# A change to a kernel

A Trainium2 kernel in raw Bass. Each change is traced through the code before it is run; then its result is given, and at the end why.

## The inputs

From the reference program:

~~~python
D_MODEL = 1024
BATCH = 1
SEQ = 512
DEPTH = 2
HEAD_DIM = 64
BLOCK = 128
EPS = 1e-6
NEG = -1e30
A_HEADS = 8
A_KV_HEADS = 2
IDX_HEADS = 8
IDX_DIM = 64
TOPK_MAX = 256
LRU_WIDTH = 512
LRU_BLOCKS = 8
CONV_WIDTH = 4
LRU_C = 8.0
C_HEADS = 8
Q_LORA = 256
KV_LORA = 128
QK_NOPE = 64
QK_ROPE = 32
V_DIM = 64
ROPE_THETA = 10000.0
D_HEADS = 8
D_KV_HEADS = 2
WINDOW = 128
N_BRANCH = 4
BRANCH_WIDTH = 512
N_ALIBI = A_HEADS + D_HEADS
D_FF = 2816
IN_SPLITS = (A_HEADS * HEAD_DIM, A_KV_HEADS * HEAD_DIM, A_KV_HEADS * HEAD_DIM,
             IDX_HEADS * IDX_DIM, IDX_DIM, IDX_HEADS,
             LRU_WIDTH, LRU_WIDTH,
             Q_LORA, KV_LORA + QK_ROPE,
             D_HEADS * HEAD_DIM, D_KV_HEADS * HEAD_DIM, D_KV_HEADS * HEAD_DIM,
             N_BRANCH * D_MODEL)
IN_WIDTH = sum(IN_SPLITS)
kernel_name = "hybrid_gated_dsa_rglru_mla_swa_macaron"
gather_rows = jax.vmap(lambda rows, idx: rows[idx])
~~~

The reference program's inputs, by name, type and shape:

~~~text
x: float32 [1, 512, 1024]
c: float32 [1, 1024]
w_ada: float32 [2, 1024, 9216]
b_ada: float32 [2, 9216]
norm_g: float32 [2, 6, 1024]
ffn1_w_in: float32 [2, 1024, 5632]
ffn1_w_out: float32 [2, 2816, 1024]
w_in: float32 [2, 1024, 7656]
conv_w: float32 [2, 4, 512]
conv_b: float32 [2, 512]
lru_wa: float32 [2, 8, 64, 64]
lru_ba: float32 [2, 512]
lru_wx: float32 [2, 8, 64, 64]
lru_bx: float32 [2, 512]
lru_lambda: float32 [2, 512]
mla_g_q: float32 [2, 256]
mla_g_kv: float32 [2, 128]
mla_w_uq: float32 [2, 256, 768]
mla_w_ukv: float32 [2, 128, 1024]
swa_sinks: float32 [2, 8]
w_branch: float32 [2, 4, 512, 1024]
w_out: float32 [2, 1024, 1024]
ffn2_w_in: float32 [2, 1024, 5632]
ffn2_w_out: float32 [2, 2816, 1024]
~~~

## The kernel

This version passes the check below. Parts that the changes do not touch are left out, as marked.

~~~python
from contextlib import ExitStack
import numpy as np
import concourse.bass as bass
from concourse import mybir
F32 = mybir.dt.float32
F32R = mybir.dt.float32r
ALU = mybir.AluOpType
ACT = mybir.ActivationFunctionType
AX_X = mybir.AxisListType.X
P = 128
DEPTH, D, T, FF = 2, 1024, 512, 2816
KD = D // P
TB = T // P
FT = FF // P
HEADS, HD = 8, 64
NOPE, ROPE = 64, 32
TOPK = min(256, T // 4)
NADA = 9
EPS = 1e-6
BIG = 1e30
A_SCALE = HD ** -0.5
C_SCALE = (NOPE + ROPE) ** -0.5
SLOPES = [2.0 ** (-8.0 * i / 16) for i in range(1, 17)]
SLOPE = {"D": SLOPES[:8], "A": SLOPES[8:]}
LRU_T = 512 // P
UNROLL = 4
RING, LEAD = 4, 3
# ... lines 28 to 33 left out
NPAR = _at
# ... lines 35 to 42 left out
S_SLOTS, PT_SLOTS = 4, 3
def mixer_schedule():
    def halves(units):
        for it in units:
# ... lines 47 to 49 left out
        queue = [(a, b, len(items), list(items)) for a, b, items in fills]
# ... lines 51 to 102 left out
MIXER = list(mixer_schedule())
# ... lines 104 to 109 left out
MIX_UNITS = [it for it in MIXER if it[0] in UNIT_KINDS]
# ... lines 111 to 118 left out
FFN_UNITS = 2 * FT + FT
U_FFN = (0, FFN_UNITS + len(MIX_UNITS))
U_MIX = FFN_UNITS
UNITS = 2 * FFN_UNITS + len(MIX_UNITS)
assert UNITS % RING == 0
# ... lines 124 to 130 stand in the diff
def ada_chunks(l, f):
    return ADA_FFN[f] - (2 if f == 1 and l == DEPTH - 1 else 0)
def ends(l, n):
    return l == DEPTH - 1 and n == 2
class Signal:
    def __init__(self, sem, per_layer, start=0):
# ... lines 137 to 143 stand in the diff
        def at(name, shape, dt, where):
            return nc.alloc_sbuf_tensor_at(name, shape, dt, offset=base + where)
        K = 1024
        x = at("x", [P, TB, D], F32, 0)
        hH = at("h_high", [P, KD, T], F32R, 16 * K)
        hL = at("h_low", [P, KD, T], F32R, 32 * K)
        raw = at("w_raw", [P, RING, 1024], F32, 48 * K)
        wH = at("w_high", [P, RING, 1024], F32R, 64 * K)
        wL = at("w_low", [P, RING, 1024], F32R, 80 * K)
        M0 = 96 * K
        fH = at("ffn_high", [P, FT, T], F32R, M0)
        fL = at("ffn_low", [P, FT, T], F32R, M0 + FT * 2 * K)
        Z0 = M0 + 88 * K
# ... lines 157 to 160 left out
        silu_c = at("silu_c", [P, D], F32, X0 + 8 * K)
# ... lines 162 to 174 stand in the diff
        hu = at("h_full", [P, 2, 2 * P], F32, X0 + 10 * K)
        yH = [at(f"y_high{i}", [P, 4, T], F32R, M0 + 16 * K * i) for i in range(2)]
# ... lines 177 to 224 left out
        ident = tiny("ident", P)
        ones = tiny("ones", P)
        parv = tiny("parv", NPAR + 1)
        mone = parv[:, NPAR:NPAR + 1]
        all_par = at("all_par", [P, DEPTH, NPAR], F32, C0 + marks["at"])
        marks["at"] += (4 * DEPTH * NPAR + 31) // 32 * 32
        mod = tiny("mod", NADA * KD)
        vecA = tiny("vec_scale", KD)
        vecC = tiny("vec_gate", KD)
        mod_sum = tiny("mod_sum", KD)
        ms = tiny("mean_sq", 8)
        rs = tiny("rstd_tok", 8)
        mhalf = tiny("minus_half", 8)
# ... lines 238 to 241 left out
        recip = tiny("recip", 8)
        skt = tiny("sink_tmp", 16)
        ssq0, ssq0e, ssq1, msy, rsy = (wi[:, TB * i:TB * (i + 1)] for i in range(5))
        sx = wi[:, 20:20 + 2 * TB]
        sxe, msx, rsx = wi[:, 28:28 + TB], rsum[:, 0:TB], rsum[:, TB:2 * TB]
# ... lines 247 to 251 left out
        bank = [ctx.enter_context(nc.psum_tensor(f"bank{i}", [P, T], F32)) for i in range(8)]
        def sig(name, per_layer, start=0):
            return Signal(ctx.enter_context(nc.semaphore(name)), per_layer, start)
        per_slot = UNITS // RING
        raw_full = [sig(f"raw_full{i}", 16 * per_slot) for i in range(RING)]
        hi_ready = [sig(f"hi_ready{i}", per_slot) for i in range(RING)]
        lo_ready = [sig(f"lo_ready{i}", per_slot, 1) for i in range(RING)]
        unit_done = [sig(f"unit_done{i}", per_slot, 1) for i in range(RING)]
        consts_in = sig("consts_in", 0)
        x_loaded = sig("x_loaded", 0)
        ada_full = [sig(f"ada_full{i}", 16 * NADA * 4) for i in range(2)]
        ada_used = sig("ada_used", 8 * NADA, 2)
        ada_start_in = [sig(f"ada_start_in{i}", 0) for i in range(ADA_GROUPS)]
        ada_free = sig("ada_free", 2)
        c_tanh = sig("c_tanh", 0)
        silu_ready = sig("silu_ready", 0)
        silu_saved = sig("silu_saved", 0)
        silu_in = sig("silu_in", C_IN)
# ... lines 270 to 274 left out
        NB = 3
        CN = 3
# ... lines 277 to 287 left out
        y_done = sig("y_done", (TB - 1) * NB)
        ssq1_ready = sig("ssq1_ready", TB * NB)
# ... lines 290 to 303 stand in the diff
        v_evicted = sig("v_evicted", V_USES, 2)
# ... lines 305 to 352 left out
        def split_high(eng, l, u, i=0):
            l, slot, n = use_of(l, u)
            eng.wait_ge(raw_full[slot].sem, raw_full[slot].at(l, 16 * (n + i + 1)))
            eng.wait_ge(unit_done[slot].sem, unit_done[slot].at(l, n + i))
            eng.activation(wH[:, slot], raw[:, slot], ACT.Copy).then_inc(hi_ready[slot].sem, 1)
        def split_low(eng, l, u, i=0):
            l, slot, n = use_of(l, u)
            eng.wait_ge(hi_ready[slot].sem, hi_ready[slot].at(l, n + i + 1))
            eng.tensor_tensor(wL[:, slot], raw[:, slot], wH[:, slot].bitcast(F32), ALU.subtract
                              ).then_inc(lo_ready[slot].sem, 1)
        def unit_ready(eng, l, u, i=0):
            l, slot, n = use_of(l, u)
            eng.wait_ge(lo_ready[slot].sem, lo_ready[slot].at(l, n + i + 1))
            return slot
# ... lines 367 to 369 left out
        def product(eng, o, slot, col, rows, rhs_h, rhs_l, first, last):
            a, b = wH[rows, slot, col:col + P], wL[rows, slot, col:col + P]
            eng.matmul(o, a, rhs_h, start=first, stop=False)
            eng.matmul(o, a, rhs_l, start=False, stop=False)
            return eng.matmul(o, b, rhs_h, start=False, stop=last)
        def token_product(eng, o, slot, kt, lhs_h, lhs_l, first, last):
            a, b = wH[:, slot, kt * T:(kt + 1) * T], wL[:, slot, kt * T:(kt + 1) * T]
            eng.matmul(o, lhs_h, a, start=first, stop=False)
# ... lines 378 to 385 stand in the diff
            else:
                wait_unit(eng, l, u_last)
        block = ctx.enter_context(nc.Block())
        @block.sync
# ... lines 390 to 407 stand in the diff
                    return
                sp.wait_ge(lo_ready[slot].sem, lo_ready[slot].at(ll, n + i))
                src = stream[bass.ds(l * UNITS + u + RING * i, 1)]
                sp.dma_start(raw[:, slot], src.rearrange("a p n -> p (a n)")).then_inc(raw_full[slot].sem, 16)
            def load_ada(s, src, l, n):
                sp.wait_ge(ada_used.sem, ada_used.at(l, n + s - 1))
                sp.dma_start(ada_raw[:, s % 2], src.rearrange("a b p n -> p (a b n)")).then_inc(
# ... lines 415 to 460 left out
        def _(pool):
# ... lines 462 to 490 stand in the diff
                        for pp in range(2):
                            pool.wait_ge(ffn_hi.sem, ffn_hi.at(l, f * FT + 2 * i + pp + 1))
                            m = bass.ds(2 * i + pp, 1)
                            pool.tensor_tensor(fL[:, m, :], act[:, pp:pp + 1, :], fH[:, m, :].bitcast(F32),
# ... lines 495 to 508 stand in the diff
            wait_unit(s, l, U_OF[it])
            s.activation(dst, bank_of(it)[:, :], ACT.Copy, scale=scale).then_inc(u_evicted.sem, 1)
        def merged_high(s, l, m0):
            for m in (m0, m0 + 1):
                s.wait_ge(merged_ready.sem, merged_ready.at(l, m + 1))
                s.activation(mH[:, m], merged[:, m], ACT.Copy).then_inc(mhi_ready.sem, 1)
# ... lines 515 to 683 left out
        def _(s):
            def gain_evict(l, n, b):
                s.wait_ge(gain_psum.sem, gain_psum.at(l, n + 1))
                s.activation(gain[:, 0:T], bank[b][:, :], ACT.Copy)
                s.activation(gain[:, T:D], bank[b + 1][:, :], ACT.Copy).then_inc(gain_ready.sem, 1)
            def squares_0(l, n, u):
                wait_unit(s, l, u)
                for tb in range(TB):
                    if tb > 1:
                        s.drain()
                    s.activation(junk[:, tb % 2], bank[4 + tb][:, :], ACT.Square, accum_out=ssq0[:, tb:tb + 1]
                                 ).then_inc(ssq0_ready.sem, 1)
# ... lines 696 to 741 stand in the diff
                        for pp in range(2):
# ... lines 743 to 745 left out
                            wait_unit(s, l, u0 + 2 * pp, i)
# ... lines 747 to 756 left out
                    if f == 0:
                        s.wait_ge(sp_in.sem, sp_in.at(l, 1))
                        s.activation(lt[1][:, :], lt[0][:, :], ACT.Exp, scale=-1.0).then_inc(sp_exp.sem, 1)
                    n = 2 * f
                    for q in range(FT - LEAD):
                        split_high(s, l, u0 + 2 * FT + q + LEAD)
                        if q == 3:
# ... lines 764 to 775 stand in the diff
        def lru_parameters(v, l):
            lam = parv[:, PAR["lam"]:PAR["lam"] + LRU_T]
# ... lines 778 to 956 left out
        def vector_attention(v, l, st):
# ... lines 958 to 985 left out
            if blk is not None:
# ... lines 987 to 989 left out
                v.tensor_tensor(yL[i][:, :, cols], bank[7][:, :].rearrange("p (t n) -> p t n", t=4),
                                yH[i][:, :, cols].bitcast(F32), ALU.subtract).then_inc(ylo_ready.sem, 1)
        @block.vector
        def _(v):
            def diagonal(dst, col):
                return v.tensor_tensor(dst, ident[:, None, :].broadcast_to([P, TB, P]),
                                       rs[:, col:col + TB][:, :, None].broadcast_to([P, TB, P]), ALU.mult)
# ... lines 997 to 1003 stand in the diff
                    if j >= 2:
# ... lines 1005 to 1011 left out
            def shift_col(which):
                c = SLOT_OF[[3, 6, 0][which]]
                return lambda j: mod[:, c * KD + j:c * KD + j + 1]
# ... lines 1015 to 1042 left out
            def mean_x(l, n, tb):
                c = slice(tb, tb + 1)
                v.wait_ge(sx_ready.sem, sx_ready.at(l, 2 * (TB * n + tb) + 2))
                v.tensor_scalar(sxe[:, c], sx[:, c], 1.0 / D, EPS, ALU.mult, ALU.add)
# ... lines 1047 to 1099 stand in the diff
                v.tensor_tensor_reduce(row, row, silu_c[:, :], 1.0, 0.0, ALU.mult, ALU.add,
                                       mod_sum[:, s:s + 1]).then_inc(ada_used.sem, 1)
            for slot in range(RING):
                v.sem_inc(lo_ready[slot].sem, 1)
            v.sem_inc(ada_used.sem, 2)
            v.sem_inc(pair_done.sem, 2)
# ... lines 1106 to 1135 stand in the diff
                    c0 = (ADA_OUT + 1) * f
# ... lines 1137 to 1178 left out
                    for q in range(FT - LEAD):
# ... lines 1180 to 1184 left out
                        if f == 0 and q < 8:
                            v.wait_ge(ada_full[q % 2].sem, ada_full[q % 2].at(l, 16 * (4 * ADA_OUT + q // 2 + 1)))
# ... lines 1187 to 1198 stand in the diff
            half = units // 2
            def step(q, kt, tb):
                a, j = q // half, q % half
                k = 2 * j + kt
                cols = slice(tb * P, (tb + 1) * P)
                return token_product(pe, bank[4 - 4 * a + tb][:, :], (u0 + q) % RING, kt, lhs_h[:, k, cols],
                                     lhs_l[:, k, cols], k == 0, k == units - 1)
            for q in range(units - RING):
# ... lines 1207 to 1215 left out
                mm.then_inc(unit_done[slot].sem, 1)
# ... lines 1217 to 1220 left out
            for tb in range(TB):
                for q in range(units - RING, units):
# ... lines 1223 to 1228 stand in the diff
                    mm.then_inc(y_done.sem, 1)
        def gain_spread(pe, l, n, b):
            pe.wait_ge(gain_in.sem, gain_in.at(l, n + 1))
            for i in range(2):
# ... lines 1233 to 1270 stand in the diff
                    it = it[1]
# ... lines 1272 to 1438 left out
        def tensor_values(pe, l, st):
# ... lines 1440 to 1446 left out
            for i in range(keys(g)[4]):
                for e in range(2):
# ... lines 1449 to 1451 left out
                    mm = pe.matmul(bank[7][HD * e:HD * e + HD, pair * P:(pair + 1) * P], vv,
                                   pt_sb[(g - 1 + e) % PT_SLOTS][:, i * P:(i + 1) * P], start=i == 0,
                                   stop=i == nk - 1)
            mm.then_inc(pv_done.sem, 1)
        @block.tensor
# ... lines 1457 to 1463 stand in the diff
                    def turn(i, units=range(4)):
                        for j in units:
# ... lines 1466 to 1468 left out
                            for k in range(KD):
                                mm = product(pe, bank[j][:, :], slot, k * P, slice(0, P), hH[:, k], hL[:, k], k == 0,
# ... lines 1471 to 1477 stand in the diff
                    def k_ready(k):
# ... lines 1479 to 1494 left out
    at = 0
# ... lines 1496 to 1517 left out
    for it in MIX_UNITS:
# ... lines 1519 to 1546 left out
    half = ROPE // 2
# ... lines 1548 to 1553 left out
    mixc = np.concatenate([dist, causal, (rope * np.float32(-C_SCALE)).astype(np.float32), rope, window], axis=1)
    return np.concatenate([np.eye(P), np.ones((P, P))], axis=1).astype(np.float32), mixc.astype(np.float32)
def kernel(**inputs):
# ... lines 1557 to 1564 left out
    stream = np.concatenate(parts, axis=0)
# ... lines 1566 to 1572 stand in the diff
        g, gn = _feature_major(a["norm_g"][l]), _feature_major(a["norm_g"][nxt[l]])
# ... lines 1574 to 1579 left out
    pars = np.stack(pars, axis=1)
    par0 = np.concatenate([_feature_major(a["b_ada"][0])[:, :2 * KD], _feature_major(a["norm_g"][0])[:, :KD]], axis=1)
    lruw = np.zeros((DEPTH, P, 2 * LRU_T, P), np.float32)
    for i, name in enumerate(("lru_wa", "lru_wx")):
        for n in range(8):
            rows = slice(64 * (n % 2), 64 * (n % 2) + 64)
            lruw[:, rows, LRU_T * i + n // 2, rows] = a[name][:, n]
# ... lines 1587 to 1592 stand in the diff
    arrays = {k: np.ascontiguousarray(v) for k, v in arrays.items()}
    nc = bacc.Bacc("TRN2", target_bir_lowering=False, num_devices=1)
    args = [nc.dram_tensor(k, v.shape, F32, kind="ExternalInput").ap() for k, v in arrays.items()]
    args.append(nc.dram_tensor("out", (P, TB, D), F32, kind="ExternalOutput").ap())
# ... lines 1597 to 1600 left out
~~~

## The check

Each version is built for the chip and then run in the instruction-level simulator with its race detector on. The run must end, and the outputs must be finite and agree with the reference within bounds. A version can fail by a data race, a semaphore race, a deadlock, NaN or inf, wrong values, a read of memory that it has not written, or a refusal by the build. The simulator fills memory that was never written with NaN and refuses most reads of bytes that still belong to an earlier tile.

## Change 1, to the kernel above

~~~diff
--- before.py
+++ after.py
@@ -124,7 +124,7 @@
 U_OF = {it: U_MIX + i for i, it in enumerate(MIX_UNITS)}
 ADA_FFN = (5, 3)
 ADA_OUT = ADA_FFN[0]
-ADA_GROUPS = 8
+ADA_GROUPS = KD
 ADA_ROWS = [[[], [0], [1], [2]], [[3], [4], [5, 6], [7]]]
 ADA_LOADS = [[[], [0, 1], [2], [3]], [[4], [5], [6], [7]]]
 C_IN = 32
@@ -137,7 +137,7 @@
         self.sem, self.per_layer, self.start = sem, per_layer, start
     def at(self, l, n):
         return l * self.per_layer + (self.start + n)
-def trunk_kernel(nc, stream, ada, ada0, pars, par0, cvec, consts, mixc, lruw, x_in, out):
+def trunk_kernel(nc, stream, ada, ada0, pars, par0, cvec, ccol, consts, mixc, lruw, x_in, out):
     with ExitStack() as ctx:
         base = 16512
         marks = {}
@@ -162,13 +162,14 @@
         ada_start = at("ada_start", [P, 2 * KD, D], F32, M0)
         c_row = at("c_row", [P, D], F32, M0 + 64 * K)
         silu_start = at("silu_start", [P, D], F32, M0 + 68 * K)
+        x_start = at("x_start", [P, TB, D], F32, M0 + 72 * K)
         silu_dram = nc.dram_tensor("silu_row", (1, D), F32, kind="Internal").ap()
         sq = at("squares", [P, 2, T], F32, Z0)
         diag2 = at("diag2", [P, 2, TB, P], F32, Z0 + 4 * K)
         tu = at("norm_tmp", [P, 2, T], F32, X0 + 8 * K)
         gain = at("post_gain", [P, D], F32, Z0)
         gain_diag = at("gain_diag", [P, 2, 4, P], F32, Z0 + 4 * K)
-        diag = at("rstd_diag", [P, TB, P], F32, Z0 + 4 * K)
+        xn = [at(f"x_norm{i}", [P, T], F32, Z0 + 4 * K * i) for i in range(2)]
         junk = at("squares_out", [P, 2, T], mybir.dt.bfloat16, Z0 + 6 * K)
         yg0 = at("y_gain_0", [P, TB, T], F32, X0)
         yg1 = at("y_gain_1", [P, T], F32, X0 + 8 * K)
@@ -290,14 +291,27 @@
         msy_ready = sig("msy_ready", TB * NB)
         rsy_ready = sig("rsy_ready", TB * NB)
         x_ready = sig("x_ready", 2 * TB * NB)
-        sx_ready = sig("sx_ready", 2 * TB * NB, 2 * TB)
-        msx_ready = sig("msx_ready", TB * NB, TB)
-        rsx_ready = sig("rsx_ready", TB * NB, TB)
-        diag_ready = sig("diag_ready", TB * NB, TB)
-        tr_ready = sig("h_t_ready", KD * NB)
-        hu_ready = sig("h_full_ready", 2 * KD * NB)
-        hh_ready = sig("h_high_ready", 2 * KD * NB + CN)
-        h_ready = sig("h_ready", 2 * KD * NB + CN)
+        sx_ready = sig("sx_ready", 2 * TB * NB)
+        msx_ready = sig("msx_ready", TB * NB)
+        rsx_ready = sig("rsx_ready", TB * NB)
+        xn_ready = sig("x_norm_ready", TB * NB)
+        tr_ready = sig("h_t_ready", 4 * TB * NB, -4 * TB)
+        hu_ready = sig("h_full_ready", 2 * KD * NB, -2 * KD)
+        hh_ready = sig("h_high_ready", 2 * KD * NB + CN, -2 * KD)
+        h_ready = sig("h_ready_even", KD * NB + CN, -KD)
+        ho_ready = sig("h_ready_odd", KD * NB, -KD)
+        late_in = sig("late_consts_in", 0)
+        silu_col_ready = sig("silu_col_ready", 0)
+        start_sq = sig("start_squares", 0)
+        start_ms = sig("start_mean", 0)
+        start_rs = sig("start_rstd", 0)
+        start_xn = sig("start_x_norm", 0)
+        start_scale = sig("start_scale", 0)
+        start_vec = sig("start_vectors", 0)
+        start_tr = sig("start_x_t", 0)
+        start_hu = sig("start_h_full", 0)
+        start_hh = sig("start_h_high", 0)
+        start_h = sig("start_h", 0)
         mixc_in = sig("mixer_consts_in", 16)
         lru_in = sig("lru_w_in", 16)
         u_evicted = sig("u_evicted", len(U_BANK), 2)
@@ -378,8 +392,12 @@
             eng.matmul(o, lhs_l, a, start=False, stop=False)
             return eng.matmul(o, lhs_h, b, start=False, stop=last)
         def h_at(n):
-            return 2 * KD * (n + 1) + (CN if n == 1 else 0)
-        H_C = 2 * KD * 2
+            return 2 * KD * (n + 1) + (CN if n >= 1 else 0)
+        def even_at(n):
+            return KD * (n + 1) + (CN if n >= 1 else 0)
+        HH_C, H_C = 2 * KD * 2, KD * 2
+        def tr_at(n, tb):
+            return 4 * TB * (n + 1) + 4 * tb
         def wait_y(eng, l, n, tb, u_last):
             if tb < TB - 1:
                 eng.wait_ge(y_done.sem, y_done.at(l, (TB - 1) * n + tb + 1))
@@ -390,18 +408,17 @@
         def _(sp):
             sp.dma_start(c_row[:, :], cvec.partition_broadcast(P)).then_inc(consts_in.sem, 16)
             sp.dma_start(parv[:, 0:3 * KD], par0).then_inc(consts_in.sem, 16)
+            sp.dma_start(skt[:, 0:KD], ccol).then_inc(consts_in.sem, 16)
             sp.dma_start(ident[:, :], consts[:, 0:P]).then_inc(consts_in.sem, 16)
-            sp.dma_start(ones[:, :], consts[:, P:2 * P]).then_inc(consts_in.sem, 16)
-            sp.dma_start(all_par[:, :, :], pars).then_inc(consts_in.sem, 16)
-            rows = 2 * KD // ADA_GROUPS
-            for g in range(ADA_GROUPS):
-                sp.dma_start(ada_start[:, rows * g:rows * (g + 1)], ada0[:, rows * g:rows * (g + 1)]
-                             ).then_inc(ada_start_in[g].sem, 16)
-                if g == ADA_GROUPS // 2 - 1:
+            sp.dma_start(x[:, :, :], x_in).then_inc(x_loaded.sem, 16)
+            for g in range(KD):
+                sp.dma_start(ada_start[:, 2 * g:2 * g + 2], ada0[:, 2 * g:2 * g + 2]).then_inc(ada_start_in[g].sem, 16)
+                if g == 0:
                     for u in range(LEAD):
                         sp.dma_start(raw[:, u], stream[u]).then_inc(raw_full[u].sem, 16)
-                    sp.dma_start(x[:, :, :], x_in).then_inc(x_loaded.sem, 16)
             sp.dma_start(raw[:, LEAD], stream[LEAD]).then_inc(raw_full[LEAD].sem, 16)
+            sp.dma_start(ones[:, :], consts[:, P:2 * P]).then_inc(late_in.sem, 16)
+            sp.dma_start(all_par[:, :, :], pars).then_inc(late_in.sem, 16)
             def load_unit(l, u, i=0):
                 ll, slot, n = use_of(l, u)
                 if ll == DEPTH:
@@ -462,29 +479,42 @@
             pool.memset(mhalf[:, :], -0.5).then_inc(setup_done.sem, 1)
             pool.memset(mone, -1.0).then_inc(setup_done.sem, 1)
             pool.wait_ge(setup_done.sem, 2)
-            def rstd_diag(l, n, tb):
+            def rstd_y(l, n, tb):
+                c = slice(tb, tb + 1)
+                pool.wait_ge(msy_ready.sem, msy_ready.at(l, TB * n + tb + 1))
+                pool.tensor_tensor(rsy[:, c], msy[:, c], mhalf[:, 0:1], ALU.pow).then_inc(rsy_ready.sem, 1)
+            def rstd_x(l, n, tb):
                 c = slice(tb, tb + 1)
                 pool.wait_ge(msx_ready.sem, msx_ready.at(l, TB * n + tb + 1))
                 pool.tensor_tensor(rsx[:, c], msx[:, c], mhalf[:, 0:1], ALU.pow).then_inc(rsx_ready.sem, 1)
-                pool.wait_ge(rsx_ready.sem, rsx_ready.at(l, TB * n + tb + 1))
-                pool.tensor_tensor(diag[:, tb], ident[:, :], rsx[:, c].broadcast_to([P, P]), ALU.mult
-                                   ).then_inc(diag_ready.sem, 1)
-            def closing(l, n):
-                for tb in range(TB):
-                    c = slice(tb, tb + 1)
-                    pool.wait_ge(msy_ready.sem, msy_ready.at(l, TB * n + tb + 1))
-                    pool.tensor_tensor(rsy[:, c], msy[:, c], mhalf[:, 0:1], ALU.pow).then_inc(rsy_ready.sem, 1)
-                    if not ends(l, n):
-                        rstd_diag(l, n, tb)
+            def h_low_odd(l, n, i):
+                pair, j = i // KD, i % KD
+                cols = slice(2 * P * pair, 2 * P * (pair + 1))
+                pool.wait_ge(hh_ready.sem, hh_ready.at(l, h_at(n) + i + 1))
+                pool.tensor_tensor(hL[:, j, cols], hu[:, i % 2], hH[:, j, cols].bitcast(F32), ALU.subtract
+                                   ).then_inc(ho_ready.sem, 1)
+            def boundary(l, n, u_last):
+                for tb in range(TB - 1):
+                    rstd_y(l, n, tb)
+                    if tb < 2:
+                        rstd_x(l, n, tb)
+                split_low(pool, l, u_last + 1)
+                h_low_odd(l, n, 1)
+                rstd_x(l, n, 2)
+                h_low_odd(l, n, 3)
+                rstd_y(l, n, 3)
+                h_low_odd(l, n, 5)
+                rstd_x(l, n, 3)
+                for i in range(7, 2 * KD, 2):
+                    h_low_odd(l, n, i)
             def reciprocals(l, g):
                 _, b, h, _, _ = keys(g)
                 c = 8 * (b % 2) + h
                 pool.wait_ge(probs_ready.sem, probs_ready.at(l, g + 1))
                 pool.tensor_tensor(recip[:, g % 8:g % 8 + 1], rsum[:, c:c + 1], mone, ALU.pow
                                    ).then_inc(recip_ready.sem, 1)
-            pool.wait_ge(consts_in.sem, 16 * 5)
-            for tb in range(TB):
-                rstd_diag(0, -1, tb)
+            pool.wait_ge(start_ms.sem, 1)
+            pool.tensor_tensor(rsx, msx, mhalf[:, 0:TB], ALU.pow).then_inc(start_rs.sem, 1)
             for l in range(DEPTH):
                 for f in range(2):
                     def turn(i):
@@ -495,14 +525,18 @@
                                                ALU.subtract).then_inc(ffn_lo.sem, 1)
                     with pool.Fori(0, FT // 2) as i:
                         turn(i)
-                    closing(l, 2 * f)
+                    if ends(l, 2 * f):
+                        for tb in range(TB):
+                            rstd_y(l, 2 * f, tb)
+                    else:
+                        boundary(l, 2 * f, U_FFN[f] + FFN_UNITS - 1)
                     if f == 0:
                         pool.wait_ge(ms_ready.sem, ms_ready.at(l, 1))
                         pool.tensor_tensor(rs[:, 0:2 * TB], ms[:, 0:2 * TB], mhalf[:, 0:2 * TB], ALU.pow
                                            ).then_inc(rs_ready.sem, 1)
                         for g in range(NS):
                             reciprocals(l, g)
-                        closing(l, 1)
+                        boundary(l, 1, U_OF[("out", KD - 1)])
         def bank_of(it):
             return bank[2 if it == ("in", "ckv", 0) else U_BANK[it] % 2]
         def evict(s, l, it, dst, scale=1.0):
@@ -696,46 +730,79 @@
             def squares_x(tb, half):
                 s.activation(junk[:, half], x[:, tb, T * half:T * half + T], ACT.Square,
                              accum_out=sx[:, TB * half + tb:TB * half + tb + 1]).then_inc(sx_ready.sem, 1)
-            def closing(l, n, u_last):
-                for tb in range(TB):
-                    s.drain()
-                    wait_y(s, l, n, tb, u_last)
-                    s.activation(junk[:, 0], bank[tb][:, :], ACT.Square, accum_out=ssq1[:, tb:tb + 1]
-                                 ).then_inc(ssq1_ready.sem, 1)
-                    if ends(l, n):
-                        continue
+            def squares_y(l, n, tb, u_last):
+                s.drain()
+                wait_y(s, l, n, tb, u_last)
+                s.activation(junk[:, 0], bank[tb][:, :], ACT.Square, accum_out=ssq1[:, tb:tb + 1]
+                             ).then_inc(ssq1_ready.sem, 1)
+            def squares_of_x(l, n, tb):
+                for half in range(2):
+                    s.wait_ge(x_ready.sem, x_ready.at(l, 2 * (TB * n + tb) + half + 1))
+                    squares_x(tb, half)
+            def x_norm(l, n, tb):
+                s.wait_ge(rsx_ready.sem, rsx_ready.at(l, TB * n + tb + 1))
+                if tb > 0:
+                    s.wait_ge(tr_ready.sem, tr_ready.at(l, tr_at(n, tb)))
+                for half in range(2):
+                    op = s.activation(xn[half][:, :], x[:, tb, T * half:T * half + T], ACT.Copy,
+                                      scale=rsx[:, tb:tb + 1])
+                op.then_inc(xn_ready.sem, 1)
+            def h_high(l, n, i):
+                pair, j = i // KD, i % KD
+                s.wait_ge(hu_ready.sem, hu_ready.at(l, 2 * KD * (n + 1) + i + 1))
+                s.activation(hH[:, j, 2 * P * pair:2 * P * (pair + 1)], hu[:, i % 2], ACT.Copy
+                             ).then_inc(hh_ready.sem, 1)
+            def boundary(l, n, u_last):
+                for tb in range(TB - 1):
+                    squares_y(l, n, tb, u_last)
                     if tb == 2:
                         split_high(s, l, u_last + 1)
-                    for half in range(2):
-                        s.wait_ge(x_ready.sem, x_ready.at(l, 2 * (TB * n + tb) + half + 1))
-                        squares_x(tb, half)
-                    if tb == 2:
-                        split_high(s, l, u_last + 2)
-                        split_high(s, l, u_last + 3)
-            def opening(l, n, u_first):
-                for i in range(2 * KD):
-                    pair, j = i // KD, i % KD
-                    if i == KD:
-                        split_high(s, l, u_first + LEAD)
-                    s.wait_ge(hu_ready.sem, hu_ready.at(l, 2 * KD * (n + 1) + i + 1))
-                    s.activation(hH[:, j, 2 * P * pair:2 * P * (pair + 1)], hu[:, i % 2], ACT.Copy
-                                 ).then_inc(hh_ready.sem, 1)
+                    squares_of_x(l, n, tb)
+                    if tb < 2:
+                        x_norm(l, n, tb)
+                split_high(s, l, u_last + 2)
+                h_high(l, n, 0)
+                h_high(l, n, 1)
+                split_high(s, l, u_last + 3)
+                squares_y(l, n, 3, u_last)
+                x_norm(l, n, 2)
+                h_high(l, n, 2)
+                h_high(l, n, 3)
+                squares_of_x(l, n, 3)
+                for i in range(4, KD):
+                    h_high(l, n, i)
+                x_norm(l, n, 3)
+                split_high(s, l, u_last + 4)
+                for i in range(KD, 2 * KD):
+                    h_high(l, n, i)
             def shift_col(which):
                 c = SLOT_OF[[3, 6, 0][which]]
                 return lambda j: mod[:, c * KD + j:c * KD + j + 1]
-            s.wait_ge(consts_in.sem, 16 * 5)
+            s.wait_ge(consts_in.sem, 16 * 4)
             s.activation(silu_start[:, :], c_row[:, :], ACT.Tanh, scale=0.5).then_inc(c_tanh.sem, 1)
+            s.activation(skt[:, KD:2 * KD], skt[:, 0:KD], ACT.Tanh, scale=0.5).then_inc(c_tanh.sem, 1)
+            s.wait_ge(x_loaded.sem, 16)
+            for tb in range(2):
+                if tb:
+                    s.drain()
+                s.activation(junk[:, :, :].rearrange("p a n -> p (a n)"), x[:, tb], ACT.Square,
+                             accum_out=sx[:, tb:tb + 1]).then_inc(start_sq.sem, 1)
+            s.wait_ge(start_rs.sem, 1)
+            for tb in range(TB):
+                s.activation(x_start[:, tb], x[:, tb], ACT.Copy, scale=rsx[:, tb:tb + 1]).then_inc(start_xn.sem, 1)
             for u in range(LEAD):
-                s.wait_ge(raw_full[u].sem, 16)
-                s.wait_ge(unit_done[u].sem, 1)
-                s.activation(wH[:, u], raw[:, u], ACT.Copy).then_inc(hi_ready[u].sem, 1)
-            s.wait_ge(x_loaded.sem, 16)
-            for i in range(2 * TB):
-                if i % 2 == 0:
-                    s.drain()
-                squares_x(i // 2, i % 2)
+                split_high(s, 0, u)
+            for j in range(KD):
+                s.wait_ge(start_tr.sem, j + 1)
+                s.wait_ge(start_vec.sem, j + 1)
+                if j >= 2:
+                    s.wait_ge(start_h.sem, j - 1)
+                s.activation(tu[:, j % 2], bank[4 + j % 4][:, :], ACT.Identity, scale=vecA[:, j:j + 1],
+                             bias=mod[:, 7 * KD + j:7 * KD + j + 1]).then_inc(start_hu.sem, 1)
+                s.drain()
+                s.activation(hH[:, j], tu[:, j % 2], ACT.Copy).then_inc(start_hh.sem, 1)
+            split_high(s, 0, LEAD)
             for l in range(DEPTH):
-                opening(l, -1, U_FFN[0])
                 for f in range(2):
                     u0 = U_FFN[f]
                     def turn(i, first=False):
@@ -764,12 +831,15 @@
                             gain_evict(l, n, 0)
                         if q == FT // 2:
                             squares_0(l, n, u0 + 2 * FT + FT // 2 - 1)
-                    closing(l, n, u0 + FFN_UNITS - 1)
+                    u_last = u0 + FFN_UNITS - 1
+                    if ends(l, n):
+                        for tb in range(TB):
+                            squares_y(l, n, tb, u_last)
+                    else:
+                        boundary(l, n, u_last)
                     if f == 0:
-                        opening(l, 0, U_MIX)
                         scalar_mixer(s, l, split_high, gain_evict, squares_0)
-                        closing(l, 1, U_OF[("out", KD - 1)])
-                        opening(l, 1, U_FFN[1])
+                        boundary(l, 1, U_OF[("out", KD - 1)])
         def pars_load(v, l):
             v.tensor_copy(parv[:, 0:NPAR], all_par[:, bass.ds(l, 1), :].rearrange("p a n -> p (a n)"))
             v.drain()
@@ -997,7 +1067,7 @@
             def normalise(l):
                 g = PAR["g_q"]
                 def low(j):
-                    v.wait_ge(hh_ready.sem, hh_ready.at(l, H_C + j + 1))
+                    v.wait_ge(hh_ready.sem, hh_ready.at(l, HH_C + j + 1))
                     v.tensor_tensor(yL[0][:, j], tu[:, j % 2], yH[0][:, j].bitcast(F32), ALU.subtract
                                     ).then_inc(h_ready.sem, 1)
                 for j in range(CN):
@@ -1047,53 +1117,53 @@
                 v.drain()
                 v.scalar_tensor_tensor(msx[:, c], sx[:, TB + tb:TB + tb + 1], 1.0 / D, sxe[:, c], ALU.mult, ALU.add
                                        ).then_inc(msx_ready.sem, 1)
-            def closing(l, n, u_last):
-                for tb in range(TB):
-                    c = slice(tb, tb + 1)
-                    v.wait_ge(ssq1_ready.sem, ssq1_ready.at(l, TB * n + tb + 1))
-                    v.scalar_tensor_tensor(msy[:, c], ssq1[:, c], 1.0 / D, ssq0e[:, c], ALU.mult, ALU.add
-                                           ).then_inc(msy_ready.sem, 1)
-                    v.tensor_tensor(yg1[:, :], bank[tb][:, :], gain[:, T:D], ALU.mult)
-                    v.drain()
-                    v.wait_ge(rsy_ready.sem, rsy_ready.at(l, TB * n + tb + 1))
-                    for half, y in ((0, yg0[:, tb]), (1, yg1[:, :])):
-                        xt = x[:, tb, T * half:T * half + T]
-                        v.scalar_tensor_tensor(xt, y, rsy[:, c], xt, ALU.mult, ALU.add).then_inc(x_ready.sem, 1)
-                    if ends(l, n):
-                        v.drain()
-                        continue
-                    if tb == 2:
-                        split_low(v, l, u_last + 1)
-                    if tb < TB - 1:
-                        mean_x(l, n, tb)
-                    if tb == 2:
-                        split_low(v, l, u_last + 2)
-                        split_low(v, l, u_last + 3)
+            def new_x(l, n, tb):
+                c = slice(tb, tb + 1)
+                v.wait_ge(ssq1_ready.sem, ssq1_ready.at(l, TB * n + tb + 1))
+                v.scalar_tensor_tensor(msy[:, c], ssq1[:, c], 1.0 / D, ssq0e[:, c], ALU.mult, ALU.add
+                                       ).then_inc(msy_ready.sem, 1)
+                v.tensor_tensor(yg1[:, :], bank[tb][:, :], gain[:, T:D], ALU.mult)
                 v.drain()
-            def opening(l, n, u_first):
-                shift = shift_col(n % NB)
-                def low(i):
+                v.wait_ge(rsy_ready.sem, rsy_ready.at(l, TB * n + tb + 1))
+                for half, y in ((0, yg0[:, tb]), (1, yg1[:, :])):
+                    xt = x[:, tb, T * half:T * half + T]
+                    v.scalar_tensor_tensor(xt, y, rsy[:, c], xt, ALU.mult, ALU.add).then_inc(x_ready.sem, 1)
+            def boundary(l, n, u_last):
+                shift = shift_col(n)
+                def two(i):
+                    for e in (i, i + 1):
+                        pair, j = e // KD, e % KD
+                        if e >= 2:
+                            if e % 2:
+                                v.wait_ge(ho_ready.sem, ho_ready.at(l, KD * (n + 1) + e // 2))
+                            else:
+                                v.drain()
+                        if j % 2 == 0:
+                            v.wait_ge(tr_ready.sem, tr_ready.at(l, tr_at(n, 2 * pair + 1) + j // 2 + 1))
+                        v.tensor_scalar(hu[:, e % 2], bank[4 + j // 2][:, 2 * P * (j % 2):2 * P * (j % 2 + 1)],
+                                        vecA[:, j:j + 1], shift(j), ALU.mult, ALU.add).then_inc(hu_ready.sem, 1)
                     pair, j = i // KD, i % KD
                     cols = slice(2 * P * pair, 2 * P * (pair + 1))
                     v.wait_ge(hh_ready.sem, hh_ready.at(l, h_at(n) + i + 1))
-                    v.tensor_tensor(hL[:, j, cols], hu[:, i % 2], hH[:, j, cols].bitcast(F32), ALU.subtract
+                    v.tensor_tensor(hL[:, j, cols], hu[:, 0], hH[:, j, cols].bitcast(F32), ALU.subtract
                                     ).then_inc(h_ready.sem, 1)
-                for i in range(2 * KD):
-                    j = i % KD
-                    if i == 2 and (n >= 0 or l > 0):
-                        mean_x(l, n, TB - 1)
-                    if i == KD:
-                        split_low(v, l, u_first + LEAD)
-                    if i >= 2:
-                        v.drain()
-                    if j % 2 == 0:
-                        v.wait_ge(tr_ready.sem, tr_ready.at(l, KD * (n + 1) + i // 2 + 1))
-                    v.tensor_scalar(hu[:, i % 2], bank[4 + j // 2][:, 2 * P * (j % 2):2 * P * (j % 2 + 1)],
-                                    vecA[:, j:j + 1], shift(j), ALU.mult, ALU.add).then_inc(hu_ready.sem, 1)
-                    if j >= 1:
-                        low(i - 1)
-                    if j == KD - 1:
-                        low(i)
+                for tb in range(TB - 1):
+                    new_x(l, n, tb)
+                    if tb < 2:
+                        mean_x(l, n, tb)
+                two(0)
+                split_low(v, l, u_last + 2)
+                mean_x(l, n, 2)
+                split_low(v, l, u_last + 3)
+                two(2)
+                v.drain()
+                new_x(l, n, 3)
+                two(4)
+                mean_x(l, n, 3)
+                two(6)
+                split_low(v, l, u_last + 4)
+                for i in range(KD, 2 * KD, 2):
+                    two(i)
                 v.drain()
             def ada_step(s):
                 row = ada_raw[:, s % 2]
@@ -1106,30 +1176,44 @@
             v.sem_inc(ffn_lo.sem, 2)
             v.sem_inc(u_evicted.sem, 2)
             v.sem_inc(v_evicted.sem, 2)
-            v.wait_ge(c_tanh.sem, 1)
-            v.wait_ge(consts_in.sem, 16 * 5)
+            b1 = mod_sum
+            v.wait_ge(consts_in.sem, 16 * 4)
+            v.tensor_scalar(b1[:, :], parv[:, KD:2 * KD], 1.0, None, ALU.add)
+            v.wait_ge(c_tanh.sem, 2)
+            v.scalar_tensor_tensor(skt[:, KD:2 * KD], skt[:, KD:2 * KD], 1.0, skt[:, 0:KD], ALU.add, ALU.mult)
             v.scalar_tensor_tensor(silu_start[:, :], silu_start[:, :], 1.0, c_row[:, :], ALU.add, ALU.mult)
             v.drain()
+            v.tensor_scalar(recip[:, :], skt[:, KD:2 * KD], 0.5, None, ALU.mult).then_inc(silu_col_ready.sem, 1)
             v.tensor_scalar(silu_start[:, :], silu_start[:, :], 0.5, None, ALU.mult).then_inc(silu_ready.sem, 1)
             v.drain()
-            for g in range(2 * KD):
-                if g == KD:
+            v.wait_ge(x_loaded.sem, 16)
+            for tb in (2, 3):
+                v.tensor_tensor_reduce(c_row[:, :], x[:, tb], x[:, tb], 1.0, 0.0, ALU.mult, ALU.add, sx[:, tb:tb + 1])
+                v.drain()
+            v.wait_ge(start_sq.sem, 2)
+            v.tensor_scalar(msx, sx[:, 0:TB], 1.0 / D, EPS, ALU.mult, ALU.add).then_inc(start_ms.sem, 1)
+            def start_low(j):
+                v.wait_ge(start_hh.sem, j + 1)
+                v.tensor_tensor(hL[:, j], tu[:, j % 2], hH[:, j].bitcast(F32), ALU.subtract).then_inc(start_h.sem, 1)
+            for j in range(KD):
+                v.wait_ge(ada_start_in[j].sem, 16)
+                v.tensor_tensor_reduce(ada_start[:, 2 * j], ada_start[:, 2 * j], silu_start[:, :], 1.0, parv[:, j:j + 1],
+                                       ALU.mult, ALU.add, mod[:, 7 * KD + j:7 * KD + j + 1])
+                v.drain()
+                v.wait_ge(start_scale.sem, j + 1)
+                v.scalar_tensor_tensor(vecA[:, j:j + 1], bank[3][:, j:j + 1], b1[:, j:j + 1],
+                                       parv[:, 2 * KD + j:2 * KD + j + 1], ALU.add, ALU.mult).then_inc(start_vec.sem, 1)
+                if j == 1:
                     for u in range(LEAD):
-                        v.wait_ge(hi_ready[u].sem, 1)
-                        v.tensor_tensor(wL[:, u], raw[:, u], wH[:, u].bitcast(F32), ALU.subtract
-                                        ).then_inc(lo_ready[u].sem, 1)
-                if g == 2 * KD - 4:
-                    for tb in range(TB):
-                        mean_x(0, -1, tb)
-                v.wait_ge(ada_start_in[g * ADA_GROUPS // 16].sem, 16)
-                v.tensor_tensor_reduce(ada_start[:, g], ada_start[:, g], silu_start[:, :], 1.0, parv[:, g:g + 1],
-                                       ALU.mult, ALU.add, mod[:, 7 * KD + g:7 * KD + g + 1])
-            v.drain()
-            v.scalar_tensor_tensor(vecA[:, :], mod[:, 8 * KD:9 * KD], 1.0, parv[:, 2 * KD:3 * KD], ALU.add, ALU.mult)
+                        split_low(v, 0, u)
+                if j >= 1:
+                    start_low(j - 1)
+            start_low(KD - 1)
+            split_low(v, 0, LEAD)
+            v.wait_ge(late_in.sem, 32)
             for l in range(DEPTH):
                 v.drain()
                 pars_load(v, l)
-                opening(l, -1, U_FFN[0])
                 v.sem_inc(ada_free.sem, 1)
                 for f in range(2):
                     u0 = U_FFN[f]
@@ -1187,12 +1271,15 @@
                             ada_step(q)
                         if f == 0 and q == 8:
                             add_bias(ADA_OUT)
-                    closing(l, n, u0 + FFN_UNITS - 1)
+                    if ends(l, n):
+                        for tb in range(TB):
+                            new_x(l, n, tb)
+                            v.drain()
+                    else:
+                        boundary(l, n, u0 + FFN_UNITS - 1)
                     if f == 0:
-                        opening(l, 0, U_MIX)
                         vector_mixer(v, l, diagonal, normalise, gain_build, gains_0)
-                        closing(l, 1, U_OF[("out", KD - 1)])
-                        opening(l, 1, U_FFN[1])
+                        boundary(l, 1, U_OF[("out", KD - 1)])
                         v.sem_inc(ada_free.sem, 1)
             v.drain()
         def out_stage(pe, l, n, u0, units, lhs_h, lhs_l, k_ready, banks_1, extra):
@@ -1223,6 +1310,8 @@
                     slot = unit_ready(pe, l, u0 + q)
                     for kt in range(2):
                         mm = step(q, kt, tb)
+                    if q == units - RING + 1 and tb >= 2 and not ends(l, n):
+                        h_block(pe, l, n, tb - 2)
                     if tb == TB - 1:
                         mm.then_inc(unit_done[slot].sem, 1)
                 if tb < TB - 1:
@@ -1233,38 +1322,83 @@
                 mm = pe.matmul(bank[b + i][:, :], ones[:, :], gain_diag[:, i].rearrange("p t n -> p (t n)"), start=True,
                                stop=True)
             mm.then_inc(gain_psum.sem, 1)
-        def opening(pe, l, n, units):
-            def h_block(tb):
-                pe.wait_ge(diag_ready.sem, diag_ready.at(l, TB * n + tb + 1))
-                for j in range(KD):
-                    at = 2 * P * (j % 2) + P * (tb % 2)
-                    mm = pe.matmul(bank[4 + j // 2][:, at:at + P], x[:, tb, j * P:(j + 1) * P], diag[:, tb],
-                                   start=True, stop=True)
-                    if tb % 2 and j % 2:
-                        mm.then_inc(tr_ready.sem, 1)
+        def h_block(pe, l, n, tb):
+            pe.wait_ge(xn_ready.sem, xn_ready.at(l, TB * n + tb + 1))
+            if tb >= 2:
+                pe.wait_ge(hu_ready.sem, hu_ready.at(l, 2 * KD * (n + 1) + KD))
+            for j in range(KD):
+                to = 2 * P * (j % 2) + P * (tb % 2)
+                mm = pe.transpose(bank[4 + j // 2][:, to:to + P], xn[j // 4][:, (j % 4) * P:(j % 4 + 1) * P], ident[:, :])
+                if j % 2:
+                    mm.then_inc(tr_ready.sem, 1)
+        def opening(pe, l, n, u_first):
+            def h_wait(pair, k):
+                i = KD * pair + k
+                if i % 2:
+                    pe.wait_ge(ho_ready.sem, ho_ready.at(l, KD * (n + 1) + i // 2 + 1))
+                else:
+                    pe.wait_ge(h_ready.sem, h_ready.at(l, even_at(n) + i // 2 + 1))
+            def unit_product(pair, k, j, slot):
+                cols = slice(2 * P * pair, 2 * P * (pair + 1))
+                return product(pe, bank[j][:, cols], slot, k * P, slice(0, P), hH[:, k, cols], hL[:, k, cols], k == 0,
+                               k == KD - 1)
             def products(pair, k):
-                cols = slice(2 * P * pair, 2 * P * (pair + 1))
-                pe.wait_ge(h_ready.sem, h_ready.at(l, h_at(n) + KD * pair + k + 1))
+                h_wait(pair, k)
                 for j, slot in enumerate(slots):
-                    mm = product(pe, bank[j][:, cols], slot, k * P, slice(0, P), hH[:, k, cols], hL[:, k, cols], k == 0,
-                                 k == KD - 1)
+                    mm = unit_product(pair, k, j, slot)
                     if pair == 1 and k == KD - 1:
                         mm.then_inc(unit_done[slot].sem, 1)
-            h_block(0)
-            h_block(1)
-            slots = [unit_ready(pe, l, u) for u in units]
-            pe.wait_ge(diag_ready.sem, diag_ready.at(l, TB * n + 3))
-            for k in range(KD - 2):
+            slots = []
+            for j in range(LEAD):
+                slots.append(unit_ready(pe, l, u_first + j))
+                for k in range(2):
+                    if j == 0:
+                        h_wait(0, k)
+                    unit_product(0, k, j, slots[j])
+            for k in range(2, KD - 2):
                 products(0, k)
-            pe.wait_ge(h_ready.sem, h_ready.at(l, h_at(n) + KD))
-            h_block(2)
-            h_block(3)
-            for k in range(KD - 2, KD):
-                products(0, k)
+            h_block(pe, l, n, 2)
+            products(0, KD - 2)
+            h_block(pe, l, n, 3)
+            products(0, KD - 1)
             for k in range(KD):
                 products(1, k)
+        def first_opening(pe):
+            def scale_row(j):
+                pe.wait_ge(ada_start_in[j].sem, 16)
+                if j >= 1:
+                    pe.wait_ge(start_vec.sem, j)
+                for k in range(KD):
+                    mm = pe.matmul(bank[3][:, j:j + 1], ada_start[:, 2 * j + 1, k * P:(k + 1) * P], recip[:, k:k + 1],
+                                   start=k == 0, stop=k == KD - 1)
+                mm.then_inc(start_scale.sem, 1)
+            def x_tile(j):
+                if j >= 4:
+                    pe.wait_ge(start_hu.sem, j - 3)
+                for tb in range(TB):
+                    mm = pe.transpose(bank[4 + j % 4][:, tb * P:(tb + 1) * P], x_start[:, tb, j * P:(j + 1) * P],
+                                      ident[:, :])
+                mm.then_inc(start_tr.sem, 1)
+            pe.wait_ge(silu_col_ready.sem, 1)
+            scale_row(0)
+            pe.wait_ge(start_xn.sem, TB)
+            for j in range(4):
+                x_tile(j)
+            slots = None
+            for k in range(KD):
+                if k + 1 < KD:
+                    scale_row(k + 1)
+                if 4 <= k + 3 < KD:
+                    x_tile(k + 3)
+                pe.wait_ge(start_h.sem, k + 1)
+                if k == 0:
+                    slots = [unit_ready(pe, 0, u) for u in range(LEAD)]
+                for j, slot in enumerate(slots):
+                    mm = product(pe, bank[j][:, :], slot, k * P, slice(0, P), hH[:, k], hL[:, k], k == 0, k == KD - 1)
+                    if k == KD - 1:
+                        mm.then_inc(unit_done[slot].sem, 1)
         def tensor_mixer(pe, l):
-            opening(pe, l, 0, [U_OF[it] for it in MIXER[:LEAD]])
+            opening(pe, l, 0, U_MIX)
             for it in MIXER[LEAD:]:
                 first, last = (True, False) if it[0] == "half" else (it not in HALVED, True)
                 if it[0] == "half":
@@ -1457,7 +1591,9 @@
         def _(pe):
             for slot in range(RING):
                 pe.sem_inc(unit_done[slot].sem, 1)
-            pe.wait_ge(consts_in.sem, 16 * 5)
+            pe.wait_ge(consts_in.sem, 16 * 4)
+            first_opening(pe)
+            pe.wait_ge(late_in.sem, 32)
             for l in range(DEPTH):
                 for f in range(2):
                     u0 = U_FFN[f]
@@ -1471,7 +1607,10 @@
                                              k == KD - 1)
                             mm.then_inc(unit_done[slot].sem, 1)
                     pe.wait_ge(pair_done.sem, pair_done.at(l, f * FT))
-                    opening(pe, l, 1 if f else -1, [u0 + j for j in range(LEAD)])
+                    if f == 1:
+                        opening(pe, l, 1, u0)
+                    elif l > 0:
+                        opening(pe, l - 1, 2, UNITS)
                     turn(0, range(LEAD, 4))
                     with pe.Fori(1, FT // 2) as i:
                         turn(i)
@@ -1566,7 +1705,8 @@
     w_ada = a["w_ada"].reshape(DEPTH, D, NADA, KD, P).transpose(0, 2, 3, 4, 1)
     nxt = [min(l + 1, DEPTH - 1) for l in range(DEPTH)]
     ada = np.concatenate([np.concatenate([w_ada[l, 2:], w_ada[nxt[l], :2]]) for l in range(DEPTH)])
-    ada0 = w_ada[0, :2].reshape(2 * KD, P, D).transpose(1, 0, 2)
+    scale0 = a["w_ada"][0][:, D:2 * D].reshape(KD, P, KD, P).transpose(1, 2, 0, 3).reshape(P, KD, D)
+    ada0 = np.stack([w_ada[0, 0].transpose(1, 0, 2), scale0], axis=2).reshape(P, 2 * KD, D)
     pars = []
     for l in range(DEPTH):
         b, bn = _feature_major(a["b_ada"][l]), _feature_major(a["b_ada"][nxt[l]])
@@ -1587,6 +1727,7 @@
     consts, mixc = _constants()
     arrays = {
         "stream": stream, "ada": ada, "ada0": ada0, "pars": pars, "par0": par0, "cvec": a["c"],
+        "ccol": a["c"][0].reshape(KD, P).T,
         "consts": consts, "mixc": mixc, "lruw": lruw,
         "x_in": a["x"][0].reshape(TB, P, D).transpose(1, 0, 2),
     }
~~~

### Trace

1. The diff, in order.
 - `ADA_GROUPS = KD` is still 8. The signature gains `ccol`.
 - `x_start` is added at M0+72K and `xn` at Z0 and Z0+4K. `diag` goes.
 - Signals are rebased: `tr_ready`, `hu_ready`, `hh_ready`, `h_ready` (even), new `ho_ready` (odd), `late_in` and the `start_*` set.
 - `h_at`, `even_at`, `HH_C`, `H_C` and `tr_at` change.
 - SP start loads are reordered.
 - Pool gains `rstd_y`, `rstd_x`, `h_low_odd` and `boundary`, with one `split_low`.
 - Scalar gains `x_norm`, `h_high`, `boundary` and a new start. Vector gains `new_x`, `two`, `boundary` and a new start.
 - PE gains `h_block` inside `out_stage`, a new `opening` and `first_opening`.
 - The host side changes `ada0` and adds `ccol`.

2. Space. `ada_start` takes M0..M0+64K, `c_row` 64..68K, `silu_start` 68..72K and `x_start` 16K from 72K, ending at 88K = Z0. Each `xn` is 2K: Z0..2K and Z0+4..6K. `junk` is Z0+6..8K. `gain` is Z0..4K, so `xn[0]` covers only `gain[:, 0:T]`, while `new_x` reads `gain[:, T:D]`. The first write of `xn[0]` waits `rsx_ready`, fed by Vector's `mean_x`, later than its `yg0` work. This is sound.

3. Counts for l=0.
 - `tr_at(0,0)` = 16, minus 16 = 0. Each `h_block` adds 4, three boundaries add 48 = 4\*TB\*NB.
 - `hh`: n=0 gives 0..16. `HH_C` = 32-16 = 16, then CN gives 19. `h_at(1)` = 35-16 = 19 and n=2 starts at 35, ending at 51 = 2\*KD\*NB+CN.
 - Even: `H_C` 16-8 = 8, `even_at(1)` = 19-8 = 11, ending at 27 = 24+3.
 - Odd: 0, 8, 16, ending at 24.
 All agree.

4. Start data. `consts_in` receives four DMAs (`c_row`, `parv`, `skt`, `ident`), and the waits are 64. `scale0` has layout [p, j, k, m], so `ada_start[:, 2j+1, kP:(k+1)P]` contracts p against `recip[:, k]`, silu of `ccol`. `b1` adds 1 to the bias, and `vecA` = (psum + b1)\*g. This is correct. `recip` is written before `silu_col_ready`. `ones` and `all_par` are read after `late_in` 32.

5. Can the start deadlock? Vector j=0 needs `start_scale` 1, which PE gives at once. At j=1 it needs scale 2, which PE issues at k=0 before waiting `start_h` 1. Vector then does the three `split_low` calls, whose highs Scalar makes before its j loop, and `start_low(0)`. PE at k=1 runs `x_tile(4)` on bank 4 after `start_hu` 1, when Scalar has read bank 4. At k=4, `x_tile(7)` waits `start_hu` 4. Scalar at j=7 waits `start_h` 6. The cycle never closes. Bank 3 alternates by `start_vec` and `start_scale`, so PE and Vector do not meet there.

6. Can the boundary deadlock? PE at tb=2 does two units, then `h_block(0)`, waiting for `x_norm(0)`, which needs y block 0 only. At tb=3 the first unit raises `unit_done`, releasing `split_high(u_last+1)`. `h_block(1)` needs `x_norm(1)`, which needs block 0 transposed. Pool does `h_low_odd(1)` then `rstd_x(2)`, and Scalar has `h_high(1)` before `x_norm(2)`. Vector's `new_x(3)` needs `rstd_y(3)`, after odd 3, whose high precedes `squares_of_x(3)`. `h_block(2)` needs `hu_ready` 8, from `two(6)`, whose e=7 waits odd count 3, i.e. i=5, before Pool's `rstd_x(3)`. It all progresses.

7. PSUM. `h_block(0)` overwrites banks 4..7 after `xn_ready`, following Vector's reads for `yg0` and Scalar's squares. Blocks 2 and 3 wait for `hu_ready` 8, so pair 0 is read out. `two` waits for each bank's second block by `tr_ready`. Opening products into banks 0..2 wait for `h_ready` i=0, issued after `new_x(2)`. Pair 0 of each bank finishes before pair 1's `start`, so cleared bits harm nothing.

8. Does Pool's increment of `lo_ready` mix with Vector's? For `u_last+1`, Pool waits `hi_ready`, which follows `unit_done`, which follows PE's wait on the previous low. The next Vector increment in that slot follows by the same chain. Ordered.

9. Who reads `hu`, and who frees it? `hu` is X0+10K..12K. In each boundary `hu[:, 1]` (X0+11..12K) is now read by Pool:
 `pool.tensor_tensor(hL[:, j, cols], hu[:, i % 2], hH..., ALU.subtract).then_inc(ho_ready.sem, 1)`.
 Vector waits on `ho_ready` only in `two` at odd e. At e=3 it waits count 1 (i=1). At e=15 it waits `KD*(n+1)+7`, which is i=13. The subtraction for i=15 is never waited on by Vector.

10. After `two(14)` Vector waits `hh_ready` for i=14, subtracts and drains. A Vector drain says nothing about Pool. Then `boundary(l, 1, ...)` is followed by `v.sem_inc(ada_free.sem, 1)`. `silu_c` is `[P, D]` at X0+8K..12K and contains `hu`. `ada_free` is the signal that the X0 area may be refilled. Before the change Vector made every low half itself, so its `hh_ready` waits together with its drain covered all reads of `hu`. The removed `low(i)` for odd i took that order with it.

11. Does anything else hold the `silu_c` write? PE waits `ho_ready` for i=15 before its last products, and a unit load of SP whose `lo_ready` wait lies behind those products would carry the order. Loads up to `u_last+8` wait only on lows made inside the boundary (`split_low(v, l, u_last + 4)` comes before pair 1), so they carry none. The SP lines that place the `silu_c` load are left out. The printed release itself does not include Pool's last read. The same gap exists at the start of layer 1, after `boundary(0, 2)`, `pars_load` and `ada_free`. At the very start it is absent, since there `tu` is read by Scalar and Vector alone.

12. Remaining places. `hH` is now written while PE finishes tb=3 of `out_stage`. For the FFN the left operands are `fH` and `fL`, elsewhere. The mixer's `mH` address is left out. `x_norm` gives Copy a per-partition scale, and the ScalarE page of the Trainium skill allows pointer scales. The transposes are fp32 into fp32 PSUM.

13. Weighing. Arithmetic, counts and progress hold. The weakest access is Pool's i=15 read of `hu[:, 1]` against the refill of `silu_c` released by `ada_free`: no printed line orders them, though an unseen SP wait may. The forecast is a data race there, at the first FFN after a boundary, with moderate confidence.

Verdict before the run: it fails with a data race (chance of passing: 45 in 100).

### Result

The version failed with a data race.

~~~text
RaceCondition: Single-core race (core 0)
WRITE(silu_c_60) without proper synchronization with prior op READ(h_full_75) which is Activation instruction #765, but this WRITE is only synchronized with Activation instructions through #764. The current op is SDMA packets on HWDGE queue of SP (qSPDynamicHW) engines 0,1,2,3,4,5,6,7,8,9,10,11,12,13,14,15 (#225 on engine 0).
Prior Instruction I-3775 : ACT Activation wait:S[h_full_ready]>=32 out=[dt.float32r@h_high_50_set+3840:[[4096, 128], [1, 256]]] in=[dt.float32@h_full_75_set+256:[[512, 128], [1, 256]], 0, 1, 0] func=ActivationFunctionType.Copy  update:S[h_high_ready]++1
Current Instruction I-571 :  SP DMACopy wait:S[ada_free]>=2 out=[dt.float32@silu_c_60_set:[[1024, 128], [1, 1024]]] in=[dt.float32@silu_row_set:[[0, 128], [1, 1024]]] queue=qSPDynamicHW mode=Copy oob_is_err=True cce_op=AluOpType.bypass single_packet=False ant_dge_precooked=True  update:S[silu_in]+=16
~~~

## Trying a fix

Steps 9 to 11 found this missing release. The message names Scalar's i=15 read of `hu[:, 1]` (`h_full_ready` 32, layer 0, n=1) against `silu_c` after `ada_free` 2. Vector must await the last `ho_ready`, covering Scalar's and Pool's reads at every boundary's end.

~~~diff
--- before.py
+++ after.py
@@ -1165,4 +1165,5 @@
                 for i in range(KD, 2 * KD, 2):
                     two(i)
+                v.wait_ge(ho_ready.sem, ho_ready.at(l, KD * (n + 2)))
                 v.drain()
             def ada_step(s):
~~~

Pool's i=15 subtraction waits for Scalar's i=15 copy, so the added wait places both reads before `ada_free`. The targets are 8, 16 and 24 in layer 0, exactly the odd increments issued. Neither read needs a later Vector instruction, so no cycle closes. The remaining risk is a second fault in the second FFN, the layer change or layer 1, which the stopped run may have hidden; passing is likely. Chance of passing: 85 in 100.

The patched version passed the check.

The run confirms that the last odd wait lets the build, the simulation and its race detector pass through both layers; the patched version was not run on a chip. The patch cures the fault. It gives up the overlap of Vector's work after a boundary with Scalar's last copy and Pool's last subtraction. It sits in `boundary`, so it also covers layer 1's start. Its use after `boundary(l, 0, ...)`, where no printed `ada_free` increment follows before the next boundary, was not tested alone.

## Why change 1 failed

A refill of shared bytes must be ordered after every earlier read of them; an engine's drain covers only that engine. The rule applies here because `silu_c` contains `hu`. Before the change, Vector's own `low(i)` for the last block waited for Scalar's copy before the drain. After it, Vector waits only as far as Scalar's copy for i=14, which leaves Scalar's and Pool's reads for i=15 open when `ada_free` is raised. The Trainium skill's architecture page calls unsynced concurrent access to the same memory a real hazard; harm on a chip was not tested.

The trace in hindsight. The forecast was right, and steps 9 and 10 decided it. The trace named Pool's last read of `hu[:, 1]`; the message names Scalar's read of the same bytes, left open by the same missing wait.

Step 9 is false in "The subtraction for i=15 is never waited on by Vector": the next boundary's `two(2)`, at e=3, waits for a count that implies it, `KD*(n+2)+1` with the earlier boundary's n in the same layer. That wait comes after the release.

The result settles step 11's doubt: SP's left-out lines supplied no order that saves this refill. Step 2's claim about `gain` rests in part on left-out `yg0` lines.

To carry over. When part of a loop moves to another engine, check that the release of the shared buffer, or the refill itself, is still ordered after the last read by every engine; the releasing engine's own drain covers only itself.
